# A change to a kernel

A Trainium2 kernel in Tile for eight cores. Each change is traced through the code before it is run; then its result is given, and at the end why.

## The inputs

From the reference program:

~~~python
D_MODEL = 1024
BATCH = 1
SEQ = 1024
DEPTH = 1
CHUNK = 64
Q_BLOCK = 128
PLE_DIM = 256
DEEPNORM_ALPHA = (2 * DEPTH) ** 0.25
DEEPNORM_BETA = (8 * DEPTH) ** -0.25
LN_EPS = 1e-5
RMS_EPS = 1e-6
MIX_WIDTH = D_MODEL
HEAD_DIM = 64
POOL_WIDTH = MIX_WIDTH // 4
POOL_GROUPS = 4
POOL_GROUP_DIM = POOL_WIDTH // POOL_GROUPS
POOL_WINDOWS = (2, 4, 8, 16)
SSD_WIDTH = 3 * MIX_WIDTH // 8
SSD_HEADS = SSD_WIDTH // HEAD_DIM
SSD_GROUPS = 2
SSD_STATE = 128
SSD_CONV = 4
SSD_XBC_WIDTH = SSD_WIDTH + 2 * SSD_GROUPS * SSD_STATE
SB_WIDTH = MIX_WIDTH - POOL_WIDTH - SSD_WIDTH
SB_HEADS = SB_WIDTH // HEAD_DIM
COL_POOL = 0
COL_Z = COL_POOL + POOL_WIDTH
COL_XBC = COL_Z + SSD_WIDTH
COL_DT = COL_XBC + SSD_XBC_WIDTH
COL_Q = COL_DT + SSD_HEADS
COL_K = COL_Q + SB_WIDTH
COL_V = COL_K + SB_WIDTH
IN_COLS = COL_V + SB_WIDTH
D_FF = ((8 * D_MODEL // 3 + 255) // 256) * 256
FFN_CONV = 3
kernel_name = 'hybrid_pool_ssd_stickbreak_deepnorm_trunk'
~~~

The reference program's inputs, by name, type and shape, before any split over the cores:

~~~text
x: bfloat16 [1, 1024, 1024]
p: bfloat16 [1, 1, 1024, 256]
w_in: bfloat16 [1, 1024, 2694]
pool_w: bfloat16 [1, 4, 64, 64]
pool_scale: bfloat16 [1, 256]
ssd_conv_w: bfloat16 [1, 4, 896]
ssd_conv_b: bfloat16 [1, 896]
ssd_dt_bias: bfloat16 [1, 6]
ssd_a_log: bfloat16 [1, 6]
ssd_d: bfloat16 [1, 6]
ssd_norm_w: bfloat16 [1, 384]
w_out: bfloat16 [1, 1024, 1024]
ln1_g: bfloat16 [1, 1024]
ln1_b: bfloat16 [1, 1024]
ffn_w_up: bfloat16 [1, 1024, 5632]
ffn_conv_w: bfloat16 [1, 3, 5632]
ffn_conv_b: bfloat16 [1, 5632]
ffn_w_down: bfloat16 [1, 2816, 1024]
ln2_g: bfloat16 [1, 1024]
ln2_b: bfloat16 [1, 1024]
ple_w_gate: bfloat16 [1, 1024, 1024]
ple_w_proj: bfloat16 [1, 256, 1024]
~~~

## The kernel

This version passes the check below. Parts that the changes do not touch are left out, as marked.

~~~python
from contextlib import ExitStack
import concourse.bass as bass
import concourse.tile as tile
from concourse import mybir
from concourse.libnrt import CoreAddress, get_dma_mask_from_physical, logical_to_physical_core_id
BF = mybir.dt.bfloat16
F32 = mybir.dt.float32
ACT = mybir.ActivationFunctionType
OP = mybir.AluOpType
GROUPS = [list(range(8))]
ALPHA = 2.0 ** 0.25
NEG = -1.0e30
DEP = mybir.DependencyInfo(mybir.DependencyClass.Sync, mybir.DependencyReason.DATA)
_DUMP = ()
def input_shard_spec():
    return {}
def kernel(tc, ins, outs):
    nc = tc.nc
    es = ExitStack()
    ds = bass.ds
    pid_s = nc.sync.partition_id()
    pid_v = nc.vector.partition_id()
    pid_a = nc.scalar.partition_id()
    cst = es.enter_context(tc.sbuf_pool(name="cst", bufs=1))
    wts = es.enter_context(tc.sbuf_pool(name="wts", bufs=1))
    dmp = [0]
    def dump(name, ap, parts=128):
        if name not in _DUMP:
            return
        n = 1
        for d in ap.shape[1:]:
            n *= d
        t = cst.tile([128, 1024], BF, name="dump")
        nc.vector.memset(t[:], 0.0)
        dst = t[0:parts, 0:n]
        names = "abcd"[: len(ap.shape) - 1]
        if len(names) > 1:
            kw = {c: ap.shape[i + 1] for i, c in enumerate(names)}
            dst = dst.rearrange("p (%s) -> p %s" % (" ".join(names), " ".join(names)), **kw)
        nc.vector.tensor_copy(dst, ap)
        nc.sync.dma_start(out=outs[0][0, dmp[0] * 128:(dmp[0] + 1) * 128, :], in_=t[:])
        dmp[0] += 1
    def exchange(out_ap, in_ap, repeat=None, rearrange=None, stream=None):
        with tc.collective(replica_groups=GROUPS, shared_outs=[out_ap], sems=1, stream=stream) as cc:
            inc = cc.remote_dma_broadcast_einops(
                out_ap, in_ap, remote_sem=cc.sems[0], repeat=repeat, rearrange=rearrange)
            cc.wait_inc(cc.sems[0], inc, acquire=[out_ap])
    def after(inst, *earlier):
        for e in earlier:
            tc.add_manual_dep(inst.ins, e.ins.name, DEP, reason="load order")
    pre = []
    def load(out, in_, *gates, depth=3):
        d = nc.sync.dma_start(out=out, in_=in_)
        after(d, *gates)
        if len(pre) >= depth:
            after(d, pre[-depth])
        pre.append(d)
        return d
    x = ins["x"][0]
    win = ins["w_in"][0].rearrange("(k p) c -> p k c", p=128)
    xkv = cst.tile([128, 1024], BF, name="xkv")
    xtok = cst.tile([128, 1024], BF, name="xtok")
    xhal = cst.tile([32, 1024], BF, name="xhal")
    ms = ExitStack()
    ET = mybir.EngineType
    ms.enter_context(tc.manual_schedule(engines={ET.PE, ET.Activation, ET.DVE, ET.Pool, ET.SP}))
    mx = ExitStack()
    mxp = mx.enter_context(tc.sbuf_pool(name="mxp", bufs=1))
    wi = ExitStack()
    wip = wi.enter_context(tc.sbuf_pool(name="wip", bufs=1, side="right"))
    wxa = wip.tile([128, 8, 512], BF, name="wxa")
    wxb = wip.tile([128, 8, 384], BF, name="wxb")
    wdt = wip.tile([128, 8, 6], BF, name="wdt")
    wk = wip.tile([128, 8, 384], BF, name="wk")
    wv = wip.tile([128, 8, 384], BF, name="wv")
    wq = wip.tile([128, 8, 384], BF, name="wq")
    wp = wip.tile([128, 8, 256], BF, name="wp")
    dg = wip.tile([128, 28, 128], BF, name="dg", tag="dgz")
    prmc = cst.tile([28, 128], BF, name="prmc")
    prm = cst.tile([21, 128], BF, name="prm")
    cbr = cst.tile([1, 896], BF, name="cbr")
    hp = cst.tile([128, 3, 6], BF, name="hp")
    pwb = cst.tile([128, 2, 128], BF, name="pwb")
    rows = lambda h: h[:].flatten().rearrange("(t p) -> t p", p=128)
    mhalf = cst.tile([128, 2], F32, name="mhalf")
    nc.vector.memset(mhalf[:], -0.5)
    warm = cst.tile([128, 2], F32, name="warm")
    nc.scalar.activation(warm[:], mhalf[:], ACT.Softplus)
    nc.scalar.dma_start(out=prmc[:], in_=rows(ins["ssd_conv_w"]))
    for i, n in enumerate(("ssd_dt_bias", "ssd_a_log")):
        nc.scalar.dma_start(out=hp[:, i, :], in_=ins[n][0].partition_broadcast(128))
    nc.scalar.dma_start(out=wdt[:], in_=win[:, :, 1536:1542])
    nc.scalar.dma_start(out=cbr[:], in_=ins["ssd_conv_b"][0:1, :])
    nc.sync.dma_start(out=wxa[:, 0:4, :], in_=win[:, 0:4, 640:1152])
    nc.sync.dma_start(out=xtok[0:64, :], in_=x[ds(pid_s * 64, 64), :])
    nc.sync.dma_start(out=xtok[64:128, :], in_=x[ds(pid_s * 64 + 512, 64), :])
    nc.sync.dma_start(out=xhal[0:16, :], in_=x[ds((pid_s * 64 + 1008) % 1024, 16), :])
    nc.sync.dma_start(out=xhal[16:32, :], in_=x[ds(pid_s * 64 + 496, 16), :])
    nc.sync.dma_start(out=wxa[:, 4:8, :], in_=win[:, 4:8, 640:1152])
    nc.sync.dma_start(out=wxb[:], in_=win[:, :, 1152:1536])
    nc.sync.dma_start(out=xkv[:], in_=x[ds(pid_s * 128, 128), :])
# ... lines 102 to 109 left out
    wrm = mxp.tile([128, 512], BF, name="wrm")
    nc.vector.memset(wrm[:], 0.0)
    ident = cst.tile([128, 128], BF, name="ident")
# ... lines 113 to 115 left out
    nones = cst.tile([128, 128], BF, name="nones")
    nc.vector.memset(nones[:], -1.0)
    ones = cst.tile([128, 128], F32, name="ones")
    nc.vector.memset(ones[:], 1.0)
    ahi = 1.1875
    al = cst.tile([128, 2, 128], BF, name="al")
    for i, v in enumerate((ahi, ALPHA - ahi)):
        nc.gpsimd.tensor_scalar(al[:, i, :], ident[:], v, None, OP.mult)
    idh = cst.tile([128, 128], BF, name="idh")
    nc.gpsimd.tensor_scalar(idh[:], ident[:], 0.5, None, OP.mult)
    hrow = cst.tile([1, 128], BF, name="hrow")
    nc.vector.memset(hrow[:], 0.5)
    blk = cst.tile([128, 2], F32, name="blk")
    nc.vector.memset(blk[:], 0.0)
    nc.vector.memset(blk[0:64, 0:1], 1.0)
    nc.vector.memset(blk[64:128, 1:2], 1.0)
    nzt = cst.tile([128, 8], F32, name="nzt")
    nc.vector.memset(nzt[:], 1.0)
    nc.vector.memset(nzt[:, 0:1], 0.0)
    nz = cst.tile([128, 1], F32, name="nz")
    nc.vector.tensor_copy(nz[:], nzt[:, ds(pid_v, 1)])
    iz = cst.tile([128, 1], F32, name="iz")
    nc.vector.tensor_scalar(iz[:], nz[:], -1.0, 1.0, OP.mult, OP.add)
    qz = mxp.tile([128, 3, 2, 128], BF, name="qz")
    nc.vector.memset(qz[0:64, :, 1, :], 0.0)
    nc.vector.memset(qz[64:128, :, 0, :], 0.0)
    hsend = mxp.tile([128, 8, 2, 48], BF, name="hsend")
    nc.vector.memset(hsend[:, 0, 0, :], 0.0)
    acc3 = mxp.tile([128, 768], BF, name="acc3")
    accv = acc3[:].rearrange("p (h c) -> p h c", c=128)
    nc.vector.memset(accv[:, :, 0:64], 0.0)
    m1 = cst.tile([128, 128], F32, name="m1")
# ... lines 148 to 150 left out
    m2 = cst.tile([128, 128], F32, name="m2")
# ... lines 152 to 154 left out
    ngm = cst.tile([128, 128], BF, name="ngm")
# ... lines 156 to 159 left out
    wtab = cst.tile([128, 896], BF, name="wtab")
# ... lines 161 to 163 left out
    ntri = cst.tile([128, 128], BF, name="ntri")
# ... lines 165 to 167 left out
    cnt = cst.tile([128, 2, 64], F32, name="cnt")
# ... lines 169 to 175 left out
    psu = pm.enter_context(tc.psum_pool(name="psu", bufs=2))
    psm = pm.enter_context(tc.psum_pool(name="psm", bufs=3))
    pso = pm.enter_context(tc.psum_pool(name="pso", bufs=1))
    def pt(shape, dt=F32, name="m"):
        return psm.tile(shape, dt, name=name, tag="m")
    def spin(n):
        w = psu.tile([128, 512], F32, name="spin", tag="u")
        for i in range(n):
            nc.tensor.matmul(w[:], lhsT=wrm[:, 0:128], rhs=wrm[:], start=True, stop=True)
# ... lines 185 to 188 left out
    pcc = cst.tile([128, 28], F32, name="pcc")
    nc.vector.tensor_copy(pcc[:], pcv[:])
    dg = wip.tile([128, 28, 128], BF, name="dg", tag="dgz")
# ... lines 192 to 198 left out
    xT = mxp.tile([128, 8, 2, 80], BF, name="xT")
# ... lines 200 to 205 left out
    xTm = mxp.tile([128, 8, 128], BF, name="xTm")
# ... lines 207 to 216 left out
    dtr = mxp.tile([128, 6], F32, name="dtr")
    nc.vector.tensor_add(dtr[:], pdt[:], hp[:, 0, :])
    dt = mxp.tile([128, 6], F32, name="dt")
    nc.scalar.activation(dt[:], dtr[:], ACT.Softplus)
    ea_log = mxp.tile([128, 6], F32, name="ea_log")
# ... lines 222 to 225 left out
    adt = mxp.tile([128, 6], F32, name="adt")
    nc.vector.scalar_tensor_tensor(adt[:], dt[:], -1.0, ea_log[:], OP.mult, OP.mult)
    adt2 = mxp.tile([128, 2, 6], F32, name="adt2")
    for b in range(2):
        nc.vector.tensor_scalar(adt2[:, b, :], adt[:], blk[:, b:b + 1], None, OP.mult)
    adtM = mxp.tile([128, 6, 128], F32, name="adtM", tag="adtM")
    nc.gpsimd.tensor_tensor(adtM[:], m2[:].unsqueeze(1).to_broadcast([128, 6, 128]),
                            adt[:].unsqueeze(2).to_broadcast([128, 6, 128]), OP.mult)
    inv = cst.tile([128, 2, 2, 64], F32, name="inv")
    for t in range(2):
        for hf in range(2):
            w = float((2, 4, 8, 16)[2 * t + hf])
            s = slice(64 * hf, 64 * hf + 64)
            nc.vector.tensor_scalar_min(cnt[s, t, :], cnt[s, t, :], w)
            nc.vector.memset(inv[s, t, :, :], 1.0 / w)
    icnt = cst.tile([128, 2, 64], F32, name="icnt")
# ... lines 242 to 244 left out
    u = mxp.tile([128, 7, 2, 67], BF, name="u")
    for t0, eng in ((0, nc.scalar.copy), (3, nc.vector.tensor_copy), (6, nc.scalar.copy)):
# ... lines 247 to 255 left out
    xkT = mxp.tile([128, 8, 128], BF, name="xkT")
    pxk = [psu.tile([128, 4, 128], BF, name="pxk", tag="u") for i in range(2)]
    for k in range(8):
        nc.tensor.transpose(pxk[k // 4][:, k % 4, :], xkv[:, k * 128:(k + 1) * 128], ident[:])
    nc.vector.tensor_copy(xkT[:, 0:4, :], pxk[0][:])
    nc.scalar.copy(xkT[:, 4:8, :], pxk[1][:])
    pk = pt([128, 3, 128])
    for m in range(3):
        for k in range(8):
            nc.tensor.matmul(pk[:, m, :], lhsT=wk[:, k, m * 128:(m + 1) * 128], rhs=xkT[:, k, :],
                             start=k == 0, stop=k == 7)
    kvs = mxp.tile([128, 768], BF, name="kvs")
    nc.vector.tensor_copy(kvs[:, 0:384].rearrange("p (m q) -> p m q", m=3), pk[:])
    kvE = mxp.tile([128, 8, 768], BF, name="kvE")
    srecv = mxp.tile([128, 8, 108], F32, name="srecv")
    hprev = mxp.tile([128, 8, 2, 48], BF, name="hprev")
    ce = ExitStack()
    cc = ce.enter_context(tc.collective(replica_groups=GROUPS, shared_outs=[kvE[:], srecv[:], hprev[:]], sems=3))
    def send(i, out_ap, in_ap, **kw):
        inc = cc.remote_dma_broadcast_einops(out_ap, in_ap, remote_sem=cc.sems[i], **kw)
        cc.wait_inc(cc.sems[i], inc, acquire=[out_ap])
    th = mxp.tile([128, 7, 128], F32, name="th", tag="th")
    xa = mxp.tile([128, 7, 128], BF, name="xa")
    fl = lambda a: a.rearrange("p t c -> p (t c)")
    for t0, t1 in ((0, 4), (4, 7)):
        pc_ = psu.tile([128, 4, 128], F32, name="pconv", tag="u")
        for t in range(t0, t1):
            for j in range(4):
                nc.tensor.matmul(pc_[:, t - t0, :], lhsT=dg[:, j * 7 + t, :], rhs=u[:, t, :, j:j + 64],
                                 start=j == 0, stop=False)
            nc.tensor.matmul(pc_[:, t - t0, :], lhsT=cbr[0:1, t * 128:(t + 1) * 128], rhs=hrow[:], start=False, stop=True)
        nc.scalar.activation(th[:, t0:t1, :], pc_[:, 0:t1 - t0, :], ACT.Tanh)
        nc.vector.scalar_tensor_tensor(fl(xa[:, t0:t1, :]), fl(th[:, t0:t1, :]), 1.0, fl(pc_[:, 0:t1 - t0, :]),
                                       OP.add, OP.mult)
        if t0 == 0:
            pv = pt([128, 384])
            for k in range(8):
                nc.tensor.matmul(pv[:], lhsT=xkT[:, k, :], rhs=wv[:, k, :], start=k == 0, stop=k == 7)
            kvd = nc.scalar.copy(kvs[:, 384:768], pv[:])
            send(0, kvE[:], kvs[:], repeat="R p f -> S p R f")
    dump("xa", xa[:])
    ptr = pt([128, 5, 128], BF)
    for t in (3, 4, 0, 1, 2):
        nc.tensor.transpose(ptr[:, t, :], xa[:, t, :], ident[:])
    pdd = pt([128, 4, 6])
    nc.tensor.matmul(pdd[:, 0, :], lhsT=m1[:], rhs=adt[:], start=True, stop=True)
    nc.tensor.matmul(pdd[:, 1, :], lhsT=m2[:], rhs=adt[:], start=True, stop=True)
    nc.tensor.matmul(pdd[:, 2:4, :], lhsT=ones[:], rhs=adt2[:], start=True, stop=True)
    dec = mxp.tile([128, 4, 6], F32, name="dec")
    nc.scalar.activation(dec[:], pdd[:], ACT.Exp)
    tot = dec[:, 2:4, :]
    bch = lambda a: a.unsqueeze(2).to_broadcast([128, 6, 64])
    xst = mxp.tile([128, 6, 64], BF, name="xst")
    nc.vector.tensor_copy(xst[:].rearrange("p h c -> p (h c)"), ptr[:, 0:3, :].rearrange("p t c -> p (t c)"))
    btok = mxp.tile([128, 2, 128], BF, name="btok")
    nc.scalar.copy(btok[:], ptr[:, 3:5, :])
    xdt = mxp.tile([128, 6, 64], BF, name="xdt")
    nc.vector.tensor_tensor(xdt[:], xst[:], bch(dt[:]), OP.mult)
    xdd = mxp.tile([128, 6, 64], BF, name="xdd")
    nc.vector.tensor_tensor(xdd[:], xdt[:], bch(dec[:, 0, :]), OP.mult)
    pcb = pt([128, 2, 128])
    for g in range(2):
        nc.tensor.matmul(pcb[:, g, :], lhsT=xa[:, 3 + g, :], rhs=xa[:, 5 + g, :], start=True, stop=True)
    ssend = mxp.tile([128, 8, 108], F32, name="ssend")
    nc.vector.tensor_copy(ssend[:, :, 96:108],
                          tot.rearrange("p b h -> p (b h)").unsqueeze(1).to_broadcast([128, 8, 12]))
    for b in range(2):
        pst = pt([128, 384])
        for g in range(2):
            nc.tensor.matmul(pst[:, g * 192:(g + 1) * 192], lhsT=btok[b * 64:b * 64 + 64, g, :],
                             rhs=xdd[b * 64:b * 64 + 64, 3 * g:3 * g + 3, :].rearrange("p h c -> p (h c)"),
                             start=True, stop=True)
        nc.vector.tensor_copy(
            ssend[:, :, b * 48:b * 48 + 48].rearrange("p s (h c) -> p s h c", h=6),
            pst[:].rearrange("p (h s c) -> p s h c", h=6, s=8))
    send(1, srecv[:], ssend[:], rearrange="R p S f -> S p R f")
    sst = cc.last_trigger
    cbs = mxp.tile([128, 2, 128], BF, name="cbs")
    nc.vector.tensor_copy(cbs[:], pcb[:])
    pq = pt([128, 3, 128])
    for m in range(3):
        for k in range(8):
            nc.tensor.matmul(pq[:, m, :], lhsT=wq[:, k, m * 128:(m + 1) * 128], rhs=xTm[:, k, :],
                             start=k == 0, stop=k == 7)
    nc.scalar.mul(qz[0:64, :, 0, :], pq[0:64, :, :], 0.125)
    nc.vector.tensor_scalar(qz[64:128, :, 1, :], pq[64:128, :, :], 0.125, None, OP.mult)
    wz = wip.tile([128, 8, 384], BF, name="wz", tag="dgz")
    load(wz[:, 0:4, :], win[:, 0:4, 256:640], sst)
    load(wz[:, 4:8, :], win[:, 4:8, 256:640], sst)
    load(wp[:, 0:4, :], win[:, 0:4, 0:256], sst)
    load(wp[:, 4:8, :], win[:, 4:8, 0:256])
    wo = wts.tile([128, 8, 1024], BF, name="wo")
    wosrc = ins["w_out"][0].rearrange("(k p) c -> p k c", p=128)
    for i in range(8):
        load(wo[:, i, :], wosrc[:, i, :])
    wpj = wts.tile([128, 2, 1024], BF, name="wpj")
    for k in range(2):
        load(wpj[:, k, :], ins["ple_w_proj"][0, k * 128:k * 128 + 128, :])
    ptok = cst.tile([128, 256], BF, name="ptok")
    load(ptok[0:64, :], ins["p"][0, 0][ds(pid_s * 64, 64), :])
    load(ptok[64:128, :], ins["p"][0, 0][ds(pid_s * 64 + 512, 64), :])
    wg = wts.tile([128, 8, 1024], BF, name="wg")
# ... lines 358 to 360 left out
    fprm = cst.tile([8, 352], BF, name="fprm")
# ... lines 362 to 367 left out
    wup = wts.tile([128, 8, 2, 352], BF, name="wup")
    upsrc = ins["ffn_w_up"][0].rearrange("(k p) (g c) -> p k g c", p=128, g=2)
    for k in range(0, 8, 2):
        for g in range(2):
            load(wup[:, k:k + 2, g, :], upsrc[:, k:k + 2, g, ds(pid_s * 352, 352)])
    E6 = mxp.tile([128, 6, 128], BF, name="E6")
    G6 = mxp.tile([128, 6, 128], BF, name="G6")
    for g in range(2):
        pde = pt([128, 3, 128])
        nc.tensor.matmul(pde[:], lhsT=m1[:], rhs=adtM[:, 3 * g:3 * g + 3, :], start=True, stop=False)
        nc.tensor.matmul(pde[:], lhsT=ident[:], rhs=ngm[:].unsqueeze(1).to_broadcast([128, 3, 128]),
                         start=False, stop=True)
        nc.scalar.activation(E6[:, 3 * g:3 * g + 3, :], pde[:], ACT.Exp)
    cmask = cst.tile([128, 4, 64], BF, name="cmask")
    for j in range(4):
        nc.vector.tensor_copy(cmask[:, j, :], wtab[:, ds(pid_v * 64 + (384 - 128 * j), 64)])
    for g in range(2):
        nc.vector.tensor_tensor(G6[:, 3 * g:3 * g + 3, :], cbs[:, g, :].unsqueeze(1).to_broadcast([128, 3, 128]),
                                E6[:, 3 * g:3 * g + 3, :], OP.mult)
    xsD = mxp.tile([128, 6, 64], BF, name="xsD")
    nc.vector.tensor_tensor(xsD[:], xst[:], bch(hp[:, 2, :]), OP.mult)
    pprm = pt([128, 21], BF)
    nc.tensor.transpose(pprm[:], prm[:], ident[0:21, 0:21])
    pc = cst.tile([128, 21], F32, name="pc")
    nc.vector.tensor_copy(pc[:], pprm[:])
    units = [(7, 6), (5, 4), (3,), (2,), (1,), (0,)]
    def scores(ps, u):
        if len(u) == 2:
            for s, kb in enumerate(u):
# ... lines 397 to 415 left out
    H = lambda L, s: L[:, s * 384:(s + 1) * 384]
# ... lines 417 to 419 left out
    zt = mxp.tile([128, 384], F32, name="zt")
    zg = mxp.tile([128, 384], F32, name="zg")
    u0 = mxp.tile([128, 2, 2, 80], F32, name="u0")
    gp = nc.gpsimd
    pz = pu = None
    for i, un in enumerate(units):
        ps = psu.tile([128, 768], F32, name="ps", tag="u")
        scores(ps, un)
        kept[i] = ps
        L = mxp.tile([128, 768], BF, name="L%d" % i)
        nc.scalar.activation(L[:], ps[:], ACT.Softplus)
        Ls.append(L)
        if i == 1:
            a5 = mxp.tile([128, 384], BF, name="a5")
            nc.vector.tensor_add(a5[:], H(Ls[0], 0), H(Ls[0], 1))
            a4 = mxp.tile([128, 384], BF, name="a4")
# ... lines 436 to 438 left out
            sdec = mxp.tile([128, 6, 8, 16], F32, name="sdec", tag="th")
            ssta = mxp.tile([128, 6, 8, 16], F32, name="ssta", tag="adtM")
            sout = mxp.tile([128, 6, 8, 16], F32, name="sout")
# ... lines 442 to 450 left out
        if 2 <= i < 5:
            nacc = mxp.tile([128, 768], BF, name="acc%d" % (4 - i))
# ... lines 453 to 476 left out
    po = pso.tile([128, 3, 128], F32, name="po")
    def seg(ps, a, b, lhsT, rhs_of):
        c = a
        while c < b:
            e = min(b, (c // 512 + 1) * 512)
            nc.tensor.matmul(ps[:, c:e], lhsT=lhsT, rhs=rhs_of(c, e), start=False, stop=True, skip_group_check=True)
            c = e
    def weights(i):
# ... lines 485 to 487 left out
        else:
            ps = psu.tile([128, 768], F32, name="ps", tag="u")
# ... lines 490 to 498 left out
        W = wpool.tile([128, 768], BF, name="W")
        nc.scalar.activation(W[:], ps[:], ACT.Exp)
        return W
    def values(i, W, first, last):
        un = units[i]
        for h in range(6):
            o = 64 * (h % 2)
            vl = lambda kb: kvE[:, kb, 384 + h * 64:384 + h * 64 + 64]
            def mm(c0, c1, kb, rhs):
                nc.tensor.matmul(po[o:o + 64, h // 2, c0:c1], lhsT=vl(kb), rhs=rhs,
                                 start=first and h < 2, stop=last, skip_group_check=True)
# ... lines 510 to 514 left out
    mixT = cst.tile([128, 8, 128], BF, name="mixT")
    y1 = mxp.tile([128, 6, 64], F32, name="y1")
    hg = mxp.tile([128, 384], F32, name="hg")
    sq = mxp.tile([128, 384], F32, name="sq")
    ss = mxp.tile([128, 2], F32, name="ss")
    hgn = mxp.tile([128, 384], BF, name="hgn")
    s2 = mxp.tile([128, 2, 2, 80], F32, name="s2")
    s4 = mxp.tile([128, 2, 2, 80], F32, name="s4")
    s8 = mxp.tile([128, 2, 80], F32, name="s8")
    s16 = mxp.tile([128, 2, 80], F32, name="s16")
    pw = mxp.tile([128, 2, 2, 64], F32, name="pw")
    pd = mxp.tile([128, 2, 2, 64], BF, name="pd")
# ... lines 527 to 531 left out
    for t, hf, src in ((0, 0, s2[:, 0]), (0, 1, s4[:, 0]), (1, 0, s8[:]), (1, 1, s16[:])):
# ... lines 533 to 580 left out
    wi.close()
    ltp = es.enter_context(tc.sbuf_pool(name="ltp", bufs=1, side="right", reuse_waits="tile"))
    bc = ltp.tile([128, 2, 1024], BF, name="bc")
    for i, n in enumerate(("ln2_g", "ln2_b")):
        load(bc[:, i, :], ins[n][0].partition_broadcast(128))
    st = cst.tile([128, 2, 6], F32, name="st")
# ... lines 587 to 601 left out
    def ln_scale(st):
        mv = cst.tile([128, 2], F32, name="mv")
        nc.vector.bn_aggr(mv[:], st[:].rearrange("p a b -> p (a b)"))
        rs = cst.tile([128, 1], F32, name="rs")
        nc.vector.tensor_scalar(rs[:], mv[:, 1:2], 1e-5, None, OP.add)
        nc.gpsimd.tensor_tensor(rs[:], rs[:], mhalf[:, 0:1], OP.pow)
        return mv, rs
    pT = cst.tile([128, 2, 128], BF, name="pT")
    pp = pt([128, 2, 128], BF)
    for k in range(2):
        nc.tensor.transpose(pp[:, k, :], ptok[:, k * 128:(k + 1) * 128], ident[:])
    nc.scalar.copy(pT[:], pp[:])
    pj = cst.tile([128, 1024], BF, name="pj")
    ppj = [pt([128, 512]) for n in range(2)]
    for n in range(2):
        for k in range(2):
            nc.tensor.matmul(ppj[n][:], lhsT=pT[:, k, :], rhs=wpj[:, k, n * 512:(n + 1) * 512],
                             start=k == 0, stop=k == 1)
    spin(6)
    mv, rs = ln_scale(st)
    xh = cst.tile([128, 1024], BF, name="xh")
    x1s = cst.tile([128, 8, 128], BF, name="x1s")
    nmr = cst.tile([128, 1], F32, name="nmr")
    nc.vector.tensor_scalar(xh[:, 0:512], pwo[0][:], mv[:, 0:1], rs[:], OP.subtract, OP.mult)
    nc.vector.scalar_tensor_tensor(nmr[:], mv[:, 0:1], -1.0, rs[:], OP.mult, OP.mult)
    nc.scalar.activation(xh[:, 512:1024], pwo[1][:], ACT.Identity, bias=nmr[:], scale=rs[:])
    for n in range(2):
        for hf in range(2):
            pxh = psu.tile([128, 2, 128], BF, name="pxh", tag="u")
# ... lines 631 to 633 left out
            for i, k in enumerate(ks):
                o, src = x1s[:, k, :], pxh[:, i, :]
                if hf:
                    nc.scalar.activation(o, src, ACT.Identity, bias=pc[:, 13 + k:14 + k], scale=pc[:, 5 + k:6 + k])
                else:
                    nc.vector.tensor_scalar(o, src, pc[:, 5 + k:6 + k], pc[:, 13 + k:14 + k], OP.mult, OP.add)
    for n in range(2):
        nc.scalar.copy(pj[:, n * 512:(n + 1) * 512], ppj[n][:])
    dump("x1s", x1s[:])
    ms.close()
    pm.close()
    mx.close()
    fx = es.enter_context(tc.sbuf_pool(name="fx", bufs=1))
    psf = es.enter_context(tc.psum_pool(name="psf", bufs=3))
    psd = es.enter_context(tc.psum_pool(name="psd", bufs=1))
    wdn = [ltp.tile([128, 8, 1024], BF, name="wdn%d" % t) for t in range(2)]
    dsrc = ins["ffn_w_down"][0].rearrange("(r q) c -> r q c", r=8)
    def load_dn(tl, t, *gate):
        n = 128 if t < 2 else 96
        for r in range(0, 8, 2):
            load(tl[0:n, r:r + 2, :], dsrc[r:r + 2, t * 128:t * 128 + n, :].rearrange("r q c -> q r c"),
                 *gate)
    wdn.append(fx.tile([128, 8, 1024], BF, name="wdn2"))
    p1 = psf.tile([128, 3, 8], BF, name="p1", tag="f")
# ... lines 658 to 660 left out
    fc = cst.tile([128, 3, 8], F32, name="fc")
    nc.vector.tensor_copy(fc[:, 0:2, :], p1[:, 0:2, :])
    nc.vector.tensor_copy(fc[0:96, 2, :], p1[0:96, 2, :])
    x1E = fx.tile([128, 2, 8, 4, 128], BF, name="x1E", tag="big")
# ... lines 665 to 668 left out
    x1T = lambda k: x1s[:, k, :]
    sg = fx.tile([128, 1024], F32, name="sg")
    pgt = psf.tile([128, 1024], F32, name="pf", tag="f")
    for n in range(2):
        for k in range(8):
            nc.tensor.matmul(pgt[:, n * 512:(n + 1) * 512], lhsT=x1T(k), rhs=wg[:, k, n * 512:(n + 1) * 512],
                             start=k == 0, stop=k == 7)
    pdn = psd.tile([128, 1024], F32, name="pdn")
    for k in range(8):
        for i in range(2):
            nc.tensor.matmul(pdn[:, k * 128:(k + 1) * 128], lhsT=x1T(k), rhs=al[:, i, :],
                             start=k % 4 == 0 and i == 0, stop=False, skip_group_check=True)
    nc.scalar.activation(sg[:], pgt[:], ACT.Tanh, scale=0.5)
    ple = fx.tile([128, 1024], BF, name="ple")
    nc.vector.scalar_tensor_tensor(ple[:], sg[:], 1.0, pj[:], OP.add, OP.mult)
    cbuf = es.enter_context(tc.sbuf_pool(name="cbuf", bufs=2))
    ffr = []
    for t in range(3):
        n = 128 if t < 2 else 96
        cs = []
        for g in range(2):
            pf = psf.tile([128, 1024], F32, name="pf", tag="f")
# ... lines 691 to 697 left out
            c = cbuf.tile([128, 1024], F32, name="c%d" % g)
# ... lines 699 to 705 left out
        sl = cbuf.tile([128, 1024], F32, name="sl")
        nc.scalar.activation(sl[0:n, :], cs[0][0:n, :], ACT.Silu)
        asd = fx.tile([128, 8, 2, 64], BF, name="asd%d" % t)
# ... lines 709 to 711 left out
        fr = fx.tile([128, 8, 128], BF, name="ffr%d" % t)
        exchange(fr[0:n], asd[0:n].rearrange("p s b c -> p s (b c)"), rearrange="R p S f -> S p R f",
                 stream="a%d" % t)
        ffr.append(fr)
    for n in range(2):
        nc.tensor.matmul(pdn[:, n * 512:(n + 1) * 512], lhsT=idh[:], rhs=ple[:, n * 512:(n + 1) * 512],
                         start=False, stop=False, skip_group_check=True)
    for t in range(3):
        n = 128 if t < 2 else 96
        for hf in range(2):
            for r in range(8):
                nc.tensor.matmul(pdn[:, hf * 512:(hf + 1) * 512], lhsT=ffr[t][0:n, r, :],
                                 rhs=wdn[t][0:n, r, hf * 512:(hf + 1) * 512],
                                 start=False, stop=t == 2 and r == 7, skip_group_check=True)
    st2 = cst.tile([128, 2, 6], F32, name="st2")
    for n in range(2):
        nc.vector.bn_stats(st2[:, n, :], pdn[:, n * 512:(n + 1) * 512])
    mv, rs = ln_scale(st2)
    fin = [fx.tile([128, 512], BF, name="fin%d" % n) for n in range(2)]
    xo = [fx.tile([128, 512], BF, name="xo%d" % n) for n in range(2)]
    nc.vector.tensor_scalar(xo[0][:], pdn[:, 0:512], mv[:, 0:1], rs[:], OP.subtract, OP.mult)
    for n in range(2):
        s = slice(n * 512, (n + 1) * 512)
        if n:
            nc.vector.tensor_scalar(xo[1][:], pdn[:, s], mv[:, 0:1], rs[:], OP.subtract, OP.mult)
        nc.vector.tensor_mul(fin[n][:], xo[n][:], bc[:, 0, s])
        nc.vector.tensor_add(fin[n][:], fin[n][:], bc[:, 1, s])
    finE = [fx.tile([128, 8, 512], BF, name="finE%d" % n) for n in range(2)]
    def store(n, r, src):
        for b in range(2):
            dst = outs[0][0, b * 512:(b + 1) * 512, n * 512:(n + 1) * 512].rearrange("(r i) c -> i r c", r=8)
            nc.sync.dma_start(out=dst[:, r, :], in_=src[b * 64:b * 64 + 64])
    masks = {}
    with tc.collective(replica_groups=GROUPS, shared_outs=[f[:] for f in finE], sems=2, stream="out") as cc:
        for arm in tc.SwitchCoreId([mybir.EngineType.Pool, mybir.EngineType.SP], n=128):
# ... lines 747 to 749 left out
            to = CoreAddress.from_physical(root)
            mask = lambda c: get_dma_mask_from_physical(logical_to_physical_core_id(c, arm.node_id_4), root)
            if rank:
                for n in range(2):
                    cc.remote_dma(finE[n][:, rank, :], fin[n][:], remote_sem=cc.sems[n], pid=to.pnc,
                                  routing_id=to.rid, dma_engine_mask=mask(arm.logical))
            else:
                cc.wait_entry_barrier(synchronizes=[f[:] for f in finE])
                total = sum(bin(mask(base + r)).count("1") for r in range(1, 8))
                for n in range(2):
                    cc.wait_inc(cc.sems[n], total, acquire=[finE[n][:]])
                for n in range(2):
                    store(n, 0, fin[n][:])
                    store(n, slice(1, 8), finE[n][:, 1:8, :])
    es.close()
~~~

## The check

Each version is built for the chip and then run in the instruction-level simulator with its race detector on. The run must end, and the outputs must be finite and agree with the reference within bounds. A version can fail by a data race, a semaphore race, a deadlock, NaN or inf, wrong values, a read of memory that it has not written, or a refusal by the build. The simulator fills memory that was never written with NaN and refuses most reads of bytes that still belong to an earlier tile. Tile gives a tile its slot at its first write; tiles of one tag take their slots in the order in which the code first writes them, while other ready work may be reordered; a deadlock over slots is found when the kernel is built. The race detector takes semaphore waits and drains, with what follows from them, as order. Queue order serves between TensorE's matmuls and transposes, except in the row-tile case below; on another engine it does not order a compute instruction's write after an earlier compute instruction's read, whatever the distance. It also counts as data races, when nothing orders them, two engines on one PSUM bank and 32-partition quadrant, reads included; two matmuls from different row tiles of one tiling mode into one bank and quadrant; and two Pool instructions in which different Q7 cores both read or both write the same 16 partitions, the cores being counted from each operand's start partition. A wait on an engine's compute instruction covers its earlier compute instructions. Most reads of SBUF or PSUM bytes last written under another tensor's name are refused, padding included.

## Change 1, to the kernel above

~~~diff
--- before.py
+++ after.py
@@ -78,7 +78,8 @@
     dg = wip.tile([128, 28, 128], BF, name="dg", tag="dgz")
     prmc = cst.tile([28, 128], BF, name="prmc")
     prm = cst.tile([21, 128], BF, name="prm")
-    cbr = cst.tile([1, 896], BF, name="cbr")
+    cbr = mxp.tile([128, 896], BF, name="cbr")
+    nc.vector.memset(cbr[:], 0.0)
     hp = cst.tile([128, 3, 6], BF, name="hp")
     pwb = cst.tile([128, 2, 128], BF, name="pwb")
     rows = lambda h: h[:].flatten().rearrange("(t p) -> t p", p=128)
@@ -90,7 +91,7 @@
     for i, n in enumerate(("ssd_dt_bias", "ssd_a_log")):
         nc.scalar.dma_start(out=hp[:, i, :], in_=ins[n][0].partition_broadcast(128))
     nc.scalar.dma_start(out=wdt[:], in_=win[:, :, 1536:1542])
-    nc.scalar.dma_start(out=cbr[:], in_=ins["ssd_conv_b"][0:1, :])
+    nc.scalar.dma_start(out=cbr[0:1, :], in_=ins["ssd_conv_b"][0:1, :])
     nc.sync.dma_start(out=wxa[:, 0:4, :], in_=win[:, 0:4, 640:1152])
     nc.sync.dma_start(out=xtok[0:64, :], in_=x[ds(pid_s * 64, 64), :])
     nc.sync.dma_start(out=xtok[64:128, :], in_=x[ds(pid_s * 64 + 512, 64), :])
@@ -123,7 +124,7 @@
         nc.gpsimd.tensor_scalar(al[:, i, :], ident[:], v, None, OP.mult)
     idh = cst.tile([128, 128], BF, name="idh")
     nc.gpsimd.tensor_scalar(idh[:], ident[:], 0.5, None, OP.mult)
-    hrow = cst.tile([1, 128], BF, name="hrow")
+    hrow = cst.tile([128, 128], BF, name="hrow")
     nc.vector.memset(hrow[:], 0.5)
     blk = cst.tile([128, 2], F32, name="blk")
     nc.vector.memset(blk[:], 0.0)
@@ -231,6 +232,9 @@
     adtM = mxp.tile([128, 6, 128], F32, name="adtM", tag="adtM")
     nc.gpsimd.tensor_tensor(adtM[:], m2[:].unsqueeze(1).to_broadcast([128, 6, 128]),
                             adt[:].unsqueeze(2).to_broadcast([128, 6, 128]), OP.mult)
+    cmask = cst.tile([128, 4, 64], BF, name="cmask")
+    for j in range(4):
+        nc.vector.tensor_copy(cmask[:, j, :], wtab[:, ds(pid_v * 64 + (384 - 128 * j), 64)])
     inv = cst.tile([128, 2, 2, 64], F32, name="inv")
     for t in range(2):
         for hf in range(2):
@@ -259,13 +263,6 @@
         nc.tensor.transpose(pxk[k // 4][:, k % 4, :], xkv[:, k * 128:(k + 1) * 128], ident[:])
     nc.vector.tensor_copy(xkT[:, 0:4, :], pxk[0][:])
     nc.scalar.copy(xkT[:, 4:8, :], pxk[1][:])
-    pk = pt([128, 3, 128])
-    for m in range(3):
-        for k in range(8):
-            nc.tensor.matmul(pk[:, m, :], lhsT=wk[:, k, m * 128:(m + 1) * 128], rhs=xkT[:, k, :],
-                             start=k == 0, stop=k == 7)
-    kvs = mxp.tile([128, 768], BF, name="kvs")
-    nc.vector.tensor_copy(kvs[:, 0:384].rearrange("p (m q) -> p m q", m=3), pk[:])
     kvE = mxp.tile([128, 8, 768], BF, name="kvE")
     srecv = mxp.tile([128, 8, 108], F32, name="srecv")
     hprev = mxp.tile([128, 8, 2, 48], BF, name="hprev")
@@ -274,29 +271,6 @@
     def send(i, out_ap, in_ap, **kw):
         inc = cc.remote_dma_broadcast_einops(out_ap, in_ap, remote_sem=cc.sems[i], **kw)
         cc.wait_inc(cc.sems[i], inc, acquire=[out_ap])
-    th = mxp.tile([128, 7, 128], F32, name="th", tag="th")
-    xa = mxp.tile([128, 7, 128], BF, name="xa")
-    fl = lambda a: a.rearrange("p t c -> p (t c)")
-    for t0, t1 in ((0, 4), (4, 7)):
-        pc_ = psu.tile([128, 4, 128], F32, name="pconv", tag="u")
-        for t in range(t0, t1):
-            for j in range(4):
-                nc.tensor.matmul(pc_[:, t - t0, :], lhsT=dg[:, j * 7 + t, :], rhs=u[:, t, :, j:j + 64],
-                                 start=j == 0, stop=False)
-            nc.tensor.matmul(pc_[:, t - t0, :], lhsT=cbr[0:1, t * 128:(t + 1) * 128], rhs=hrow[:], start=False, stop=True)
-        nc.scalar.activation(th[:, t0:t1, :], pc_[:, 0:t1 - t0, :], ACT.Tanh)
-        nc.vector.scalar_tensor_tensor(fl(xa[:, t0:t1, :]), fl(th[:, t0:t1, :]), 1.0, fl(pc_[:, 0:t1 - t0, :]),
-                                       OP.add, OP.mult)
-        if t0 == 0:
-            pv = pt([128, 384])
-            for k in range(8):
-                nc.tensor.matmul(pv[:], lhsT=xkT[:, k, :], rhs=wv[:, k, :], start=k == 0, stop=k == 7)
-            kvd = nc.scalar.copy(kvs[:, 384:768], pv[:])
-            send(0, kvE[:], kvs[:], repeat="R p f -> S p R f")
-    dump("xa", xa[:])
-    ptr = pt([128, 5, 128], BF)
-    for t in (3, 4, 0, 1, 2):
-        nc.tensor.transpose(ptr[:, t, :], xa[:, t, :], ident[:])
     pdd = pt([128, 4, 6])
     nc.tensor.matmul(pdd[:, 0, :], lhsT=m1[:], rhs=adt[:], start=True, stop=True)
     nc.tensor.matmul(pdd[:, 1, :], lhsT=m2[:], rhs=adt[:], start=True, stop=True)
@@ -304,50 +278,96 @@
     dec = mxp.tile([128, 4, 6], F32, name="dec")
     nc.scalar.activation(dec[:], pdd[:], ACT.Exp)
     tot = dec[:, 2:4, :]
-    bch = lambda a: a.unsqueeze(2).to_broadcast([128, 6, 64])
-    xst = mxp.tile([128, 6, 64], BF, name="xst")
-    nc.vector.tensor_copy(xst[:].rearrange("p h c -> p (h c)"), ptr[:, 0:3, :].rearrange("p t c -> p (t c)"))
-    btok = mxp.tile([128, 2, 128], BF, name="btok")
-    nc.scalar.copy(btok[:], ptr[:, 3:5, :])
-    xdt = mxp.tile([128, 6, 64], BF, name="xdt")
-    nc.vector.tensor_tensor(xdt[:], xst[:], bch(dt[:]), OP.mult)
-    xdd = mxp.tile([128, 6, 64], BF, name="xdd")
-    nc.vector.tensor_tensor(xdd[:], xdt[:], bch(dec[:, 0, :]), OP.mult)
-    pcb = pt([128, 2, 128])
-    for g in range(2):
-        nc.tensor.matmul(pcb[:, g, :], lhsT=xa[:, 3 + g, :], rhs=xa[:, 5 + g, :], start=True, stop=True)
-    ssend = mxp.tile([128, 8, 108], F32, name="ssend")
-    nc.vector.tensor_copy(ssend[:, :, 96:108],
-                          tot.rearrange("p b h -> p (b h)").unsqueeze(1).to_broadcast([128, 8, 12]))
-    for b in range(2):
-        pst = pt([128, 384])
-        for g in range(2):
-            nc.tensor.matmul(pst[:, g * 192:(g + 1) * 192], lhsT=btok[b * 64:b * 64 + 64, g, :],
-                             rhs=xdd[b * 64:b * 64 + 64, 3 * g:3 * g + 3, :].rearrange("p h c -> p (h c)"),
-                             start=True, stop=True)
-        nc.vector.tensor_copy(
-            ssend[:, :, b * 48:b * 48 + 48].rearrange("p s (h c) -> p s h c", h=6),
-            pst[:].rearrange("p (h s c) -> p s h c", h=6, s=8))
-    send(1, srecv[:], ssend[:], rearrange="R p S f -> S p R f")
-    sst = cc.last_trigger
-    cbs = mxp.tile([128, 2, 128], BF, name="cbs")
-    nc.vector.tensor_copy(cbs[:], pcb[:])
+    E6 = mxp.tile([128, 6, 128], BF, name="E6")
+    G6 = mxp.tile([128, 6, 128], BF, name="G6")
+    def block_decays(g):
+        pde = pt([128, 3, 128])
+        nc.tensor.matmul(pde[:], lhsT=m1[:], rhs=adtM[:, 3 * g:3 * g + 3, :], start=True, stop=False)
+        nc.tensor.matmul(pde[:], lhsT=ident[:], rhs=ngm[:].unsqueeze(1).to_broadcast([128, 3, 128]),
+                         start=False, stop=True)
+        nc.scalar.activation(E6[:, 3 * g:3 * g + 3, :], pde[:], ACT.Exp)
+    block_decays(0)
+    kvs = mxp.tile([128, 768], BF, name="kvs")
+    pk = pt([128, 3, 128])
+    for m in range(3):
+        for k in range(8):
+            nc.tensor.matmul(pk[:, m, :], lhsT=wk[:, k, m * 128:(m + 1) * 128], rhs=xkT[:, k, :],
+                             start=k == 0, stop=k == 7)
+    nc.vector.tensor_copy(kvs[:, 0:384].rearrange("p (m q) -> p m q", m=3), pk[:])
+    pv = pt([128, 384])
+    for k in range(8):
+        nc.tensor.matmul(pv[:], lhsT=xkT[:, k, :], rhs=wv[:, k, :], start=k == 0, stop=k == 7)
+    nc.scalar.copy(kvs[:, 384:768], pv[:])
+    send(0, kvE[:], kvs[:], repeat="R p f -> S p R f")
+    kst = cc.last_trigger
+    th = mxp.tile([128, 7, 128], F32, name="th", tag="th")
+    xa = mxp.tile([128, 7, 128], BF, name="xa")
+    fl = lambda a: a.rearrange("p t c -> p (t c)")
+    pcs = []
+    for t0, t1 in ((0, 4), (4, 7)):
+        pc_ = psu.tile([128, 4, 128], F32, name="pconv", tag="u")
+        for t in range(t0, t1):
+            for j in range(4):
+                nc.tensor.matmul(pc_[:, t - t0, :], lhsT=dg[:, j * 7 + t, :], rhs=u[:, t, :, j:j + 64],
+                                 start=j == 0, stop=False)
+            nc.tensor.matmul(pc_[:, t - t0, :], lhsT=cbr[:, t * 128:(t + 1) * 128], rhs=hrow[:], start=False, stop=True)
+        nc.scalar.activation(th[:, t0:t1, :], pc_[:, 0:t1 - t0, :], ACT.Tanh)
+        nc.vector.scalar_tensor_tensor(fl(xa[:, t0:t1, :]), fl(th[:, t0:t1, :]), 1.0, fl(pc_[:, 0:t1 - t0, :]),
+                                       OP.add, OP.mult)
+    dump("xa", xa[:])
     pq = pt([128, 3, 128])
     for m in range(3):
         for k in range(8):
             nc.tensor.matmul(pq[:, m, :], lhsT=wq[:, k, m * 128:(m + 1) * 128], rhs=xTm[:, k, :],
                              start=k == 0, stop=k == 7)
+    ptr = pt([128, 5, 128], BF)
+    for t in (0, 1, 2, 3, 4):
+        nc.tensor.transpose(ptr[:, t, :], xa[:, t, :], ident[:])
+    pcb = pt([128, 2, 128])
+    for g in range(2):
+        nc.tensor.matmul(pcb[:, g, :], lhsT=xa[:, 3 + g, :], rhs=xa[:, 5 + g, :], start=True, stop=True)
     nc.scalar.mul(qz[0:64, :, 0, :], pq[0:64, :, :], 0.125)
+    bch = lambda a: a.unsqueeze(2).to_broadcast([128, 6, 64])
+    xst = mxp.tile([128, 6, 64], BF, name="xst")
     nc.vector.tensor_scalar(qz[64:128, :, 1, :], pq[64:128, :, :], 0.125, None, OP.mult)
+    nc.vector.tensor_copy(xst[:].rearrange("p h c -> p (h c)"), ptr[:, 0:3, :].rearrange("p t c -> p (t c)"))
+    btok = mxp.tile([128, 2, 128], BF, name="btok")
+    nc.scalar.copy(btok[:], ptr[:, 3:5, :])
+    block_decays(1)
+    xdt = mxp.tile([128, 6, 64], BF, name="xdt")
+    nc.vector.tensor_tensor(xdt[:], xst[:], bch(dt[:]), OP.mult)
+    xdd = mxp.tile([128, 6, 64], BF, name="xdd")
+    nc.vector.tensor_tensor(xdd[:], xdt[:], bch(dec[:, 0, :]), OP.mult)
+    ssend = mxp.tile([128, 8, 108], F32, name="ssend")
+    nc.gpsimd.tensor_copy(ssend[:, :, 96:108],
+                          tot.rearrange("p b h -> p (b h)").unsqueeze(1).to_broadcast([128, 8, 12]))
+    xsD = mxp.tile([128, 6, 64], BF, name="xsD")
+    def block_states():
+        for b in range(2):
+            pst = pt([128, 384])
+            for g in range(2):
+                nc.tensor.matmul(pst[:, g * 192:(g + 1) * 192], lhsT=btok[b * 64:b * 64 + 64, g, :],
+                                 rhs=xdd[b * 64:b * 64 + 64, 3 * g:3 * g + 3, :].rearrange("p h c -> p (h c)"),
+                                 start=True, stop=True)
+            nc.vector.tensor_copy(
+                ssend[:, :, b * 48:b * 48 + 48].rearrange("p s (h c) -> p s h c", h=6),
+                pst[:].rearrange("p (h s c) -> p s h c", h=6, s=8))
+        send(1, srecv[:], ssend[:], rearrange="R p S f -> S p R f")
+        for g in range(2):
+            nc.vector.tensor_tensor(G6[:, 3 * g:3 * g + 3, :], pcb[:, g, :].unsqueeze(1).to_broadcast([128, 3, 128]),
+                                    E6[:, 3 * g:3 * g + 3, :], OP.mult)
+        return cc.last_trigger
+    sst = block_states()
+    nc.gpsimd.tensor_tensor(xsD[:], xst[:], bch(hp[:, 2, :]), OP.mult)
     wz = wip.tile([128, 8, 384], BF, name="wz", tag="dgz")
-    load(wz[:, 0:4, :], win[:, 0:4, 256:640], sst)
-    load(wz[:, 4:8, :], win[:, 4:8, 256:640], sst)
-    load(wp[:, 0:4, :], win[:, 0:4, 0:256], sst)
+    load(wz[:, 0:4, :], win[:, 0:4, 256:640], kst)
+    load(wz[:, 4:8, :], win[:, 4:8, 256:640], kst)
+    load(wp[:, 0:4, :], win[:, 0:4, 0:256], kst)
     load(wp[:, 4:8, :], win[:, 4:8, 0:256])
     wo = wts.tile([128, 8, 1024], BF, name="wo")
     wosrc = ins["w_out"][0].rearrange("(k p) c -> p k c", p=128)
     for i in range(8):
-        load(wo[:, i, :], wosrc[:, i, :])
+        load(wo[:, i, :], wosrc[:, i, :], *((sst,) if i < 3 else ()))
     wpj = wts.tile([128, 2, 1024], BF, name="wpj")
     for k in range(2):
         load(wpj[:, k, :], ins["ple_w_proj"][0, k * 128:k * 128 + 128, :])
@@ -370,22 +390,6 @@
     for k in range(0, 8, 2):
         for g in range(2):
             load(wup[:, k:k + 2, g, :], upsrc[:, k:k + 2, g, ds(pid_s * 352, 352)])
-    E6 = mxp.tile([128, 6, 128], BF, name="E6")
-    G6 = mxp.tile([128, 6, 128], BF, name="G6")
-    for g in range(2):
-        pde = pt([128, 3, 128])
-        nc.tensor.matmul(pde[:], lhsT=m1[:], rhs=adtM[:, 3 * g:3 * g + 3, :], start=True, stop=False)
-        nc.tensor.matmul(pde[:], lhsT=ident[:], rhs=ngm[:].unsqueeze(1).to_broadcast([128, 3, 128]),
-                         start=False, stop=True)
-        nc.scalar.activation(E6[:, 3 * g:3 * g + 3, :], pde[:], ACT.Exp)
-    cmask = cst.tile([128, 4, 64], BF, name="cmask")
-    for j in range(4):
-        nc.vector.tensor_copy(cmask[:, j, :], wtab[:, ds(pid_v * 64 + (384 - 128 * j), 64)])
-    for g in range(2):
-        nc.vector.tensor_tensor(G6[:, 3 * g:3 * g + 3, :], cbs[:, g, :].unsqueeze(1).to_broadcast([128, 3, 128]),
-                                E6[:, 3 * g:3 * g + 3, :], OP.mult)
-    xsD = mxp.tile([128, 6, 64], BF, name="xsD")
-    nc.vector.tensor_tensor(xsD[:], xst[:], bch(hp[:, 2, :]), OP.mult)
     pprm = pt([128, 21], BF)
     nc.tensor.transpose(pprm[:], prm[:], ident[0:21, 0:21])
     pc = cst.tile([128, 21], F32, name="pc")
@@ -611,13 +615,7 @@
     for k in range(2):
         nc.tensor.transpose(pp[:, k, :], ptok[:, k * 128:(k + 1) * 128], ident[:])
     nc.scalar.copy(pT[:], pp[:])
-    pj = cst.tile([128, 1024], BF, name="pj")
-    ppj = [pt([128, 512]) for n in range(2)]
-    for n in range(2):
-        for k in range(2):
-            nc.tensor.matmul(ppj[n][:], lhsT=pT[:, k, :], rhs=wpj[:, k, n * 512:(n + 1) * 512],
-                             start=k == 0, stop=k == 1)
-    spin(6)
+    spin(9)
     mv, rs = ln_scale(st)
     xh = cst.tile([128, 1024], BF, name="xh")
     x1s = cst.tile([128, 8, 128], BF, name="x1s")
@@ -637,12 +635,19 @@
                     nc.scalar.activation(o, src, ACT.Identity, bias=pc[:, 13 + k:14 + k], scale=pc[:, 5 + k:6 + k])
                 else:
                     nc.vector.tensor_scalar(o, src, pc[:, 5 + k:6 + k], pc[:, 13 + k:14 + k], OP.mult, OP.add)
+    pj = cst.tile([128, 1024], BF, name="pj")
+    ppj = [pt([128, 512]) for n in range(2)]
     for n in range(2):
+        for k in range(2):
+            nc.tensor.matmul(ppj[n][:], lhsT=pT[:, k, :], rhs=wpj[:, k, n * 512:(n + 1) * 512],
+                             start=k == 0, stop=k == 1)
         nc.scalar.copy(pj[:, n * 512:(n + 1) * 512], ppj[n][:])
     dump("x1s", x1s[:])
     ms.close()
     pm.close()
     mx.close()
+    ms = ExitStack()
+    ms.enter_context(tc.manual_schedule(engines={ET.PE, ET.Activation, ET.DVE, ET.Pool}))
     fx = es.enter_context(tc.sbuf_pool(name="fx", bufs=1))
     psf = es.enter_context(tc.psum_pool(name="psf", bufs=3))
     psd = es.enter_context(tc.psum_pool(name="psd", bufs=1))
@@ -673,10 +678,10 @@
         for k in range(8):
             nc.tensor.matmul(pgt[:, n * 512:(n + 1) * 512], lhsT=x1T(k), rhs=wg[:, k, n * 512:(n + 1) * 512],
                              start=k == 0, stop=k == 7)
-    pdn = psd.tile([128, 1024], F32, name="pdn")
+    pdn = [psd.tile([128, 512], F32, name="pdn%d" % n) for n in range(2)]
     for k in range(8):
         for i in range(2):
-            nc.tensor.matmul(pdn[:, k * 128:(k + 1) * 128], lhsT=x1T(k), rhs=al[:, i, :],
+            nc.tensor.matmul(pdn[k // 4][:, (k % 4) * 128:(k % 4 + 1) * 128], lhsT=x1T(k), rhs=al[:, i, :],
                              start=k % 4 == 0 and i == 0, stop=False, skip_group_check=True)
     nc.scalar.activation(sg[:], pgt[:], ACT.Tanh, scale=0.5)
     ple = fx.tile([128, 1024], BF, name="ple")
@@ -714,35 +719,39 @@
                  stream="a%d" % t)
         ffr.append(fr)
     for n in range(2):
-        nc.tensor.matmul(pdn[:, n * 512:(n + 1) * 512], lhsT=idh[:], rhs=ple[:, n * 512:(n + 1) * 512],
+        nc.tensor.matmul(pdn[n][:], lhsT=idh[:], rhs=ple[:, n * 512:(n + 1) * 512],
                          start=False, stop=False, skip_group_check=True)
     for t in range(3):
         n = 128 if t < 2 else 96
         for hf in range(2):
             for r in range(8):
-                nc.tensor.matmul(pdn[:, hf * 512:(hf + 1) * 512], lhsT=ffr[t][0:n, r, :],
+                nc.tensor.matmul(pdn[hf][:], lhsT=ffr[t][0:n, r, :],
                                  rhs=wdn[t][0:n, r, hf * 512:(hf + 1) * 512],
                                  start=False, stop=t == 2 and r == 7, skip_group_check=True)
     st2 = cst.tile([128, 2, 6], F32, name="st2")
     for n in range(2):
-        nc.vector.bn_stats(st2[:, n, :], pdn[:, n * 512:(n + 1) * 512])
+        nc.vector.bn_stats(st2[:, n, :], pdn[n][:])
     mv, rs = ln_scale(st2)
-    fin = [fx.tile([128, 512], BF, name="fin%d" % n) for n in range(2)]
-    xo = [fx.tile([128, 512], BF, name="xo%d" % n) for n in range(2)]
-    nc.vector.tensor_scalar(xo[0][:], pdn[:, 0:512], mv[:, 0:1], rs[:], OP.subtract, OP.mult)
-    for n in range(2):
-        s = slice(n * 512, (n + 1) * 512)
-        if n:
-            nc.vector.tensor_scalar(xo[1][:], pdn[:, s], mv[:, 0:1], rs[:], OP.subtract, OP.mult)
-        nc.vector.tensor_mul(fin[n][:], xo[n][:], bc[:, 0, s])
-        nc.vector.tensor_add(fin[n][:], fin[n][:], bc[:, 1, s])
-    finE = [fx.tile([128, 8, 512], BF, name="finE%d" % n) for n in range(2)]
+    nmr = cst.tile([128, 1], F32, name="nmr2")
+    cuts = ((0, 256), (256, 512), (512, 1024))
+    fin = [fx.tile([128, b - a], BF, name="fin%d" % n) for n, (a, b) in enumerate(cuts)]
+    xo = [fx.tile([128, b - a], BF, name="xo%d" % n) for n, (a, b) in enumerate(cuts)]
+    for n, (a, b) in enumerate(cuts):
+        if n < 2:
+            nc.vector.tensor_scalar(xo[n][:], pdn[0][:, a:b], mv[:, 0:1], rs[:], OP.subtract, OP.mult)
+        else:
+            nc.scalar.activation(xo[n][:], pdn[1][:], ACT.Identity, bias=nmr[:], scale=rs[:])
+        nc.vector.tensor_mul(fin[n][:], xo[n][:], bc[:, 0, a:b])
+        nc.vector.tensor_add(fin[n][:], fin[n][:], bc[:, 1, a:b])
+        if n == 0:
+            nc.vector.scalar_tensor_tensor(nmr[:], mv[:, 0:1], -1.0, rs[:], OP.mult, OP.mult)
+    finE = [fx.tile([128, 8, b - a], BF, name="finE%d" % n) for n, (a, b) in enumerate(cuts)]
     def store(n, r, src):
         for b in range(2):
-            dst = outs[0][0, b * 512:(b + 1) * 512, n * 512:(n + 1) * 512].rearrange("(r i) c -> i r c", r=8)
+            dst = outs[0][0, b * 512:(b + 1) * 512, cuts[n][0]:cuts[n][1]].rearrange("(r i) c -> i r c", r=8)
             nc.sync.dma_start(out=dst[:, r, :], in_=src[b * 64:b * 64 + 64])
-    masks = {}
-    with tc.collective(replica_groups=GROUPS, shared_outs=[f[:] for f in finE], sems=2, stream="out") as cc:
+    ms.close()
+    with tc.collective(replica_groups=GROUPS, shared_outs=[f[:] for f in finE], sems=3, stream="out") as cc:
         for arm in tc.SwitchCoreId([mybir.EngineType.Pool, mybir.EngineType.SP], n=128):
             rank = arm.logical % 8
             base = arm.logical - rank
@@ -750,15 +759,19 @@
             to = CoreAddress.from_physical(root)
             mask = lambda c: get_dma_mask_from_physical(logical_to_physical_core_id(c, arm.node_id_4), root)
             if rank:
-                for n in range(2):
+                for n in range(3):
                     cc.remote_dma(finE[n][:, rank, :], fin[n][:], remote_sem=cc.sems[n], pid=to.pnc,
                                   routing_id=to.rid, dma_engine_mask=mask(arm.logical))
             else:
                 cc.wait_entry_barrier(synchronizes=[f[:] for f in finE])
                 total = sum(bin(mask(base + r)).count("1") for r in range(1, 8))
-                for n in range(2):
+                for n in range(3):
                     cc.wait_inc(cc.sems[n], total, acquire=[finE[n][:]])
-                for n in range(2):
-                    store(n, 0, fin[n][:])
-                    store(n, slice(1, 8), finE[n][:, 1:8, :])
+                with tc.manual_schedule(engines={ET.SP}):
+                    store(0, 0, fin[0][:])
+                    store(1, 0, fin[1][:])
+                    store(0, slice(1, 8), finE[0][:, 1:8, :])
+                    store(2, 0, fin[2][:])
+                    store(1, slice(1, 8), finE[1][:, 1:8, :])
+                    store(2, slice(1, 8), finE[2][:, 1:8, :])
     es.close()
~~~

### Trace

1. The hunks in order.
 - `cbr` moves from `cst` to `mxp` as [128, 896], with a memset. The DMA fills row 0.
 - `hrow` becomes [128, 128].
 - `cmask` is built earlier.
 - The `pk`/`kvs` block and the convolution are reordered. `pdd` and `block_decays(0)` come first, then `pk`, `pv`, `send(0)`, the convolution, `pq`, `ptr`, `pcb`, `block_decays(1)`, `block_states()`.
 - `cbs` is gone, and `G6` reads PSUM `pcb`.
 - The last columns of `ssend`, and `xsD`, move to Pool.
 - The load gates become `kst` and `sst`.
 - `ppj` moves behind `pxh`, and `spin(6)` becomes `spin(9)`.
 - A second manual schedule (PE, Activation, DVE, Pool) covers the FFN.
 - `pdn` becomes two one-bank tiles.
 - `fin`, `xo`, `finE` get three cuts, `sems=3`, with ordered stores.

2. `cbr`. Is anything read unwritten, or added to the sum? `nc.vector.memset(cbr[:], 0.0)` covers 128 rows, and the scalar-queue DMA then writes `cbr[0:1, :]`. The two overlap in one tile, so Tile puts a wait between them. The matmul sums 128 partitions: row 0 gives bias × 0.5, rows 1 to 127 give 0 × 0.5. `nc.vector.memset(hrow[:], 0.5)` fills all rows. The result equals the K=1 form. The bias matmul now uses all four row groups, as the `dg` matmuls into the same bank do, so no row-tile pair arises there.

3. Space. `cst` loses 1792 bytes and gains one small `nmr2`. `mxp` gains 1792 and loses `cbs` at 512. The sum shrinks. The three cuts total 512 columns less nothing: 256+256+512 = 1024, as before.

4. Moved reads. `cmask` reads `wtab`, whose tile and fill stand near lines 160 to 163, well before the new place. `block_decays(0)` reads `m1`, `adtM`, `ident` and `ngm`, all created earlier. `pdd` reads `adt` and `adt2`, also earlier. `xdd` reads `dec`, written by the Exp above it. `fl` and `bch` are defined before first use, and `pcs` is unused.

5. Slots of tag `m`, three banks, with every engine in program order. First writes run pdd, pde0, pk, pv, pq, ptr, pcb, pde1, pst0, pst1, pprm.
 - pv needs one of pdd, pde0, pk. The Exp for `dec` comes first on ACT and waits on nothing later.
 - pq, ptr and pcb reuse slots of pde0, pk, pv, whose readers (E6(0) Exp, the `kvs` copies) precede in each queue.
 - With pq, ptr, pcb live, pde1 needs pq free. Its readers are `nc.scalar.mul(qz...)` and the DVE `tensor_scalar`, both ahead of the pde1 Exp and depending only on `pq`.
 - pst0 takes ptr's slot. The readers are the `xst` copy on DVE and the `btok` copy on ACT, and pst0's own inputs need both anyway.

6. pst1 is the sharp one. Live are pcb, pde1 and pst0, and `pcb` is read by `G6` only after both pst copies in the DVE queue. If pst1 had to take pcb's slot, PE would wait for G6, which stands behind the pst1 copy: a cycle. Does it have to? pde1's only reader is `nc.scalar.activation(E6[:, 3 * g:3 * g + 3, :], pde[:], ACT.Exp)`, issued on ACT before any pst write and needing only pde1. Slots come from a pool of free ones at first write, so pde1's slot (or pst0's after its copy) serves pst1. Only strict rotation closes the cycle, and the allocator is described as a free pool. The margin is two slots for pde1, pst0, pst1 while pcb holds the third. That suffices.

7. Tag `u`, two slots: the pxk tiles are freed by the `xkT` copies, and the two pconv tiles by Tanh and the `xa` op. Both precede `ps`. Each pconv is exactly one bank. The first `spin` call is not affected.

8. New operands. `G6` takes `pcb` (PSUM) and `E6` (SBUF). The Trainium skill, PSUM page, lets a VectorE instruction take at most one tensor input from PSUM, and this takes one. `nc.gpsimd.tensor_copy(ssend[:, :, 96:108], tot...)` reads `dec` in SBUF and writes SBUF. `xsD` on Pool reads `xst` and `hp`, both SBUF, with the stride-0 form of `adtM`. Every operand of these two Pool instructions starts at partition 0, so in them the Q7 cores keep to their own partitions. `ssend` is written by Pool and DVE in disjoint columns, and the send waits for both.

9. Could a Pool wait block the other cores? `send(0)` triggers before its `wait_inc`, and the Pool `ssend` copy comes later. If the wait sits on the Pool queue, it needs every peer's trigger 0, and no peer's trigger 0 depends on anything after its own wait. The same holds for trigger 1 and `xsD`.

10. Loads. `wz` shares `dgz` with `dg`. The gate `kst` fires before the convolution, so could the load overwrite `dg` early? Tile still makes the first write of `wz` wait for `dg`'s readers, the convolution matmuls. Those need neither `wz` nor any later SP load. `wo` for i < 3 waits on `sst`, already issued in code.

11. `adtM` is now read by pde0 and pde1 before `ssta` (tag `adtM`) is written at i == 1. `th` is likewise done before `sdec`.

12. `row tile` check on pst: b=0 uses rows 0 to 63 and b=1 rows 64 to 127, in separate tiles and so in separate banks while both live. If one bank is reused, the DVE copy stands between.

13. `ppj`. `pp` is freed by the `pT` copy. At the new place `pwo` has been read by both `xh` halves. Each of the two ppj tiles is written, then copied by ACT. `pj` lies in `cst`, so it survives `mx.close()`. `spin(9)` only adds matmuls to a tile nobody reads.

14. `pdn`. psf holds 3 × 2 banks, and `pdn0` and `pdn1` hold 1 + 1: eight in all. k=0 starts `pdn[0]` and k=4 starts `pdn[1]`. Columns of k=1 have their bits cleared by k=0's start, so i=0 overwrites and i=1 adds, as the skill's PSUM page describes for one start per bank. k=3 ends at column 512, k=7 likewise. The later matmuls use start=False throughout.

15. Second manual schedule. In program order, a slot whose release stands later can hang it. `p1` and `pgt` are read before the pf tiles need a third and fourth slot. `cs[0]`, `cs[1]` and `sl` are two deep per tag and read within each trip as far as shown. Each exchange triggers before its wait. Part of the loop is left out and is not judged.

16. Tail. `nmr` is written at n=0, before ACT uses it at n=2. Identity with scale rs and bias −mean·rs equals (x − mean)·rs. ACT reads `pdn[1]` while DVE reads `pdn[0]`: different banks. `bc[:, 0, a:b]` matches widths 256, 256, 512.

17. The collective. Three sems each get one DMA per sender, and `total` sums the masks of ranks 1 to 7 for one DMA, right per semaphore. The waits on all three precede the stores. `store(1, slice(1, 8), finE[1][:, 1:8, :])` writes 64 × 7 × 256 for each of the two `b` into output columns 256 to 512. With r=0 from `fin[1]`, all eight row blocks are covered. The nested SP schedule fixes only the order of stores whose inputs are complete, and `ms.close()` precedes it.

18. Weighing. No fault was found in the printed lines. The riskiest new access is the late read of `pcb` by `G6` across pst1's slot request, closed by the E6(1) Exp that frees pde1's bank earlier. Remaining doubt: the left-out FFN lines under manual order, and the nested schedule in the arm. The forecast is a pass.

Verdict before the run: it passes the check (chance of passing: 82 in 100).

### Result

The version passed the check.

## Why change 1 passed

A near version deadlocked:

~~~text
concourse.bass_interp.DeadlockException: Deadlock detected!
Tile m_554 (needed by I-555, InstMatmult from kernel.py::285) is waiting for a slot of tag 'm' (without tag= or offset=, a tile's tag is its name) of pool 'psm' (bufs=3); all of that tag's slots are held by m_520, m_545, m_551.
If the tiles on a line above must be live at the same time, raise bufs= for their tag or give some of them another tag.
Core 0, ins I-556, InstMatmult from kernel.py::286 deadlocked waiting for instruction I-555, InstMatmult from kernel.py::285 to start in instruction I-556
[cut]
~~~

From that version to this one:

~~~diff
--- before.py
+++ after.py
@@ -327,5 +327,4 @@
     for g in range(2):
         nc.tensor.matmul(pcb[:, g, :], lhsT=xa[:, 3 + g, :], rhs=xa[:, 5 + g, :], start=True, stop=True)
-    block_decays(1)
     nc.scalar.mul(qz[0:64, :, 0, :], pq[0:64, :, :], 0.125)
     bch = lambda a: a.unsqueeze(2).to_broadcast([128, 6, 64])
@@ -335,4 +334,5 @@
     btok = mxp.tile([128, 2, 128], BF, name="btok")
     nc.scalar.copy(btok[:], ptr[:, 3:5, :])
+    block_decays(1)
     xdt = mxp.tile([128, 6, 64], BF, name="xdt")
     nc.vector.tensor_tensor(xdt[:], xst[:], bch(dt[:]), OP.mult)
~~~

The tightest place is tag `m` of pool `psm`, three slots, around `block_decays(1)`. `pq`, `ptr` and `pcb` are then all live, so the tile `pde` of `block_decays(1)` needs one of them released. The engines run in program order under the manual schedule.

In this version `nc.scalar.mul(qz[0:64, :, 0, :], pq[0:64, :, :], 0.125)` and the DVE `tensor_scalar` on `pq[64:128, :, :]` stand before `block_decays(1)`. Both need only `pq`, so its slot comes free and the two `pde` matmuls run.

The near version called `block_decays(1)` right after the `pcb` matmuls, before any reader of `pq`, `ptr` or `pcb`. Its message names a tile of tag `m`, needed by I-555, with all three slots held by m_520, m_545 and m_551. The numbers identify them: 24 matmuls of `pq` fit between 520 and 545, five transposes of `ptr` between 545 and 551, and two matmuls of `pcb` between 551 and 554, so the holders are `pq`, `ptr` and `pcb`, and m_554 is the `pde` of `block_decays(1)`. The Exp that reads `pde` would stand on ACT ahead of the `qz` multiply, so the ACT reader that should free `pq` waits behind an Exp that waits for the slot. The `btok` copy, which should help free `ptr`, stands behind the same Exp on ACT, and `G6`, the reader of `pcb`, needs `E6` from that Exp.

Later, `pst` for b=1 needs a slot while `pcb` waits for `G6`. The E6 Exp releases `pde` without needing any `pst`, so that request is met too. The deciding rule is that a tile's slot is held until its readers have run; that all three slots were held comes from the message.

On a chip. No chip run of this version is shown, and a pass in the simulator leaves that open.

The trace in hindsight. The forecast was right. Step 5 decided it: pde1 takes `pq`'s slot because both readers stand ahead of the Exp. Step 6 called pst1 "the sharp one"; the near run shows the sharper place was pde1, one step earlier.

Step 3 is right that the sum shrinks: `cbr` moves its 1792 bytes from one pool to the other, `hrow` stays at 256 bytes per partition, `cbs` gives back 512 and `nmr2` is small. Its words "The three cuts total 512 columns less nothing" are false; the cuts total 1024 columns, as its own sum says.

Step 17 is false where it says "The waits on all three precede the stores" and that the SP schedule orders only stores "whose inputs are complete". Only the declarations precede the stores. Each store out of `finE[n]` waits for the count of its own buffer, and the stores out of `fin[0]` and `fin[1]` wait for none of these counts. The SP schedule fixes the issue order while later counts may still be outstanding.

Step 9 left open where the wait sits; `cc.wait_inc` executes nothing by default and holds no engine. Steps 4 and 15 rested partly on left-out lines; the pass settles the FFN order and the nested schedule.

To carry over. When a helper that takes a PSUM slot is moved under a fixed engine order, list the tiles holding that tag's slots at the call and check that one holder's readers are all issued before it, on every engine the helper uses.
